# A change to a kernel

A Trainium2 kernel in raw Bass for eight cores. Each change is traced through the code before it is run; then its result is given, and at the end why.

## The inputs

From the reference program:

~~~python
D_MODEL = 1024
BATCH = 8
SEQ = 2048
DEPTH = 2
HEAD_DIM = 64
CONV_CH = D_MODEL // 4
LRU_WIDTH = D_MODEL // 4
LRU_HEADS = LRU_WIDTH // HEAD_DIM
ATT_WIDTH = D_MODEL // 2
ATT_HEADS = ATT_WIDTH // HEAD_DIM
D_MIX = CONV_CH + LRU_WIDTH + ATT_WIDTH
D_IN_PROJ = 2 * CONV_CH + 2 * LRU_WIDTH + 3 * ATT_WIDTH
IN_SPLITS = (CONV_CH, 2 * CONV_CH, 2 * CONV_CH + LRU_WIDTH, 2 * CONV_CH + 2 * LRU_WIDTH,
             2 * CONV_CH + 2 * LRU_WIDTH + ATT_WIDTH, 2 * CONV_CH + 2 * LRU_WIDTH + 2 * ATT_WIDTH)
CONV_KERNEL = 31
LRU_CONV_KERNEL = 4
LRU_C = 8.0
DILATED_PATTERNS = ((128, 1), (512, 4), (2048, 16))
ROPE_THETA = 10000.0
N_MEM = 256
MEM_HEADS = 4
MEM_HEAD_DIM = D_MODEL // MEM_HEADS
D_FF = 2816
FFN_CONV_KERNEL = 3
EPS = 1e-6
def setup_inputs(seed: int = 0) -> dict:
    key = jax.random.key(seed)
    ks = iter(jax.random.split(key, 40))
    L = DEPTH
    f32 = jnp.float32
    def nrm(shape, fan_in):
        return jax.random.normal(next(ks), shape, f32) * (fan_in ** -0.5)
    def gain(shape):
        return 1.0 + 0.05 * jax.random.normal(next(ks), shape, f32)
    def bias(shape):
        return 0.02 * jax.random.normal(next(ks), shape, f32)
    x = jax.random.normal(next(ks), (BATCH, SEQ, D_MODEL), f32)
    mem = jax.random.normal(next(ks), (BATCH, N_MEM, D_MODEL), f32)
    u = jax.random.uniform(next(ks), (L, LRU_WIDTH), f32, 0.9, 0.999)
    a0 = u ** (1.0 / LRU_C)
    lru_lambda = jnp.log(a0) - jnp.log1p(-a0)
    blk = LRU_WIDTH // LRU_HEADS
    return {
        "x": x,
        "mem": mem,
        "g_mix_pre": gain((L, D_MODEL)),
        "w_in": nrm((L, D_MODEL, D_IN_PROJ), D_MODEL),
        "conv_w": nrm((L, CONV_KERNEL, CONV_CH), CONV_KERNEL),
        "conv_b": bias((L, CONV_CH)),
        "conv_ln_g": gain((L, CONV_CH)),
        "conv_ln_b": bias((L, CONV_CH)),
        "lru_conv_w": nrm((L, LRU_CONV_KERNEL, LRU_WIDTH), LRU_CONV_KERNEL),
        "lru_conv_b": bias((L, LRU_WIDTH)),
        "lru_w_a": nrm((L, LRU_HEADS, blk, blk), blk),
        "lru_b_a": bias((L, LRU_WIDTH)),
        "lru_w_i": nrm((L, LRU_HEADS, blk, blk), blk),
        "lru_b_i": bias((L, LRU_WIDTH)),
        "lru_lambda": lru_lambda,
        "w_out": nrm((L, D_MIX, D_MODEL), D_MIX),
        "g_mix_post": gain((L, D_MODEL)),
        "g_mem_pre": gain((L, D_MODEL)),
        "g_mem_kv": gain((L, D_MODEL)),
        "w_mem_q": nrm((L, D_MODEL, D_MODEL), D_MODEL),
        "w_mem_kv": nrm((L, D_MODEL, 2 * D_MODEL), D_MODEL),
        "w_mem_o": nrm((L, D_MODEL, D_MODEL), D_MODEL),
        "g_mem_post": gain((L, D_MODEL)),
        "g_ffn_pre": gain((L, D_MODEL)),
        "w_up": nrm((L, D_MODEL, 2 * D_FF), D_MODEL),
        "ffn_conv_w": nrm((L, FFN_CONV_KERNEL, 2 * D_FF), FFN_CONV_KERNEL),
        "ffn_conv_b": bias((L, 2 * D_FF)),
        "w_down": nrm((L, D_FF, D_MODEL), D_FF),
        "g_ffn_post": gain((L, D_MODEL)),
    }
~~~

## The kernel

This version passes the check below. Parts that the changes do not touch are left out, as marked.

~~~python
import contextlib
import numpy as np
import concourse.bass as bass
import concourse.mybir as mybir
from concourse.bass_utils import run_bass_kernel_spmd
F32 = mybir.dt.float32
BF16 = mybir.dt.bfloat16
AF = mybir.ActivationFunctionType
ALU = mybir.AluOpType
S = 2048
D = 1024
NL = 2
TB = 512
NTB = 4
NMEM = 256
DFF = 2816
NGC = 22
HT = 1024
EPS = 1e-6
NCORES = 8
PC = {}
_o = 0
for _n, _w in [("g_mix_pre", 8), ("g_mix_post", 8), ("g_mem_pre", 8), ("g_mem_kv", 8), ("g_mem_post", 8),
               ("g_ffn_pre", 8), ("g_ffn_post", 8), ("conv_w", 62), ("conv_b", 2), ("conv_ln_g", 2),
               ("conv_ln_b", 2), ("lru_conv_w", 8), ("lru_conv_b", 2), ("lru_b_a", 2), ("lru_b_i", 2),
               ("lru_lambda", 2), ("ffn_conv_w", 132), ("ffn_conv_b", 44)]:
    PC[_n] = _o
    _o += _w
NPAR = _o
W_IN_EXT = 3584
SEMAPHORES = ["setup_sp", "setup_pool", "consts", "stage", "full", "sq", "rs", "h", "x", "y", "ynorm", "ws0", "ws1",
              "ws2", "ws3", "wv", "gw", "csn0", "csn1", "ones_v", "rope", "q", "k", "kperm", "vt", "va", "va_b", "pexp", "pmask",
              "acc", "accl", "rinv0", "rinv1", "attn", "diag", "glu_s", "glu", "conv", "convc", "lnm", "lns", "cat_a", "bx", "bg",
              "lam", "u", "ub", "gate", "decay", "beta", "lru", "memx", "memsq", "memrs", "memn", "km", "vm", "qm", "pm",
              "den", "om", "yp", "halo", "ug", "tap", "glu_f", "g", "wd0", "wd1", "yf", "out"]
def tbs(tb):
    return slice(tb * TB, (tb + 1) * TB)
class Book:
    def __init__(self, handles, past):
        self.handles, self.past = handles, past
        self.count = {s: 0 for s in handles}
        self.spot = {}
        self.seen = {}
        self.bank_of, self.in_bank, self.n_tiles = {}, {}, 0
    def hit(self, sem, *events, by=1):
        self.count[sem] += by
        for e in events:
            self.spot[e] = (sem, self.count[sem])
        return self.handles[sem], by
    def due(self, engine, *events):
        args = []
        for e in events:
            if self.past is None:
                continue
            sem, value = self.past.spot[e]
            if self.seen.get((engine, sem), 0) < value:
                self.seen[(engine, sem)] = value
                args.append((self.handles[sem], value))
        return args
    def open_tile(self, tile):
        b = self.n_tiles % 8
        self.n_tiles += 1
        before = self.in_bank.get(b)
        self.in_bank[b] = tile
        self.bank_of[tile] = b
        return b, [("emptied", before)] if before is not None else []
    def bank(self, tile):
        return self.bank_of[tile] if self.past is None else self.past.bank_of[tile]
class Weights:
    def __init__(self):
        self.order = []
        for l in range(NL):
            for p in range(4):
                self.order += [("in", l, 8 + 4 * p + i) for i in range(4)]
            for ch in range(2):
                self.order += [("in", l, ch), ("in", l, 2 + ch)]
            for ch in range(2):
                self.order += [("in", l, 4 + ch), ("in", l, 6 + ch)]
            self.order += [("out", l, tp, oc) for tp in range(2) for oc in range(8)]
            self.order += [("mkv", l, oc) for oc in range(16)]
            self.order += [("mq", l, oc) for oc in range(8)]
            self.order += [("mo", l, tp, oc) for tp in range(2) for oc in range(8)]
            for half in range(2):
                self.order += [("up", l, half, gc, which) for gc in range(NGC) for which in range(2)]
        self.index = {w: n for n, w in enumerate(self.order)}
    def slot(self, w):
        return self.index[w] % 4
def program(nc, bk, wts, dr, sb, ps):
    X, H, PAR, MSK, ONES, IDENT, CST = (sb[n] for n in ("X", "H", "PAR", "MSK", "ONES", "IDENT", "CST"))
    SQ, RS, WS, CSN = (sb[n] for n in ("SQ", "RS", "WS", "CSN"))
    CAT, VA, FS, BS, WV, PT, GW = (sb[n] for n in ("CAT", "VA", "FS", "BS", "WV", "PT", "GW"))
    RT = FS[:, 3, 32:32 + S].rearrange("p (a t) -> p a t", a=4)
    ACC = [FS[:, 0, 32:32 + S], FS[:, 1, 32:32 + S]]
    R2 = FS[:, 2, 32:32 + S]
    QT, KT = BS[:, 0, :], BS[:, 1, :]
    KTPF = FS[:, 3, 32:32 + S].bitcast(BF16).rearrange("p (a t) -> p a t", a=2)
    KTP = [KTPF[:, 0, :], KTPF[:, 1, :]]
    VTF = SQ.rearrange("p a t -> p (a t)")
    UPB = FS[:, 0, :].bitcast(BF16).rearrange("p (c t) -> p c t", c=2)
    AC = [FS[:, 1, 32:32 + S], FS[:, 2, 32:32 + S]]
    SGT = FS[:, 3, 32:32 + 2 * TB].rearrange("p (a t) -> p a t", a=2)
    DGS = [BS.rearrange("p s t -> p (s t)")[:, 0:31 * 128].rearrange("p (j n) -> p j n", j=31),
           CAT[:, 2:4, :].rearrange("p c t -> p (c t)")[:, 0:31 * 128].rearrange("p (j n) -> p j n", j=31)]
    BXP = FS[:, 0, :]
    T1, U, T2, T3 = (FS[:, i, 32:32 + S] for i in range(4))
    UB, BG = BS[:, 0, :], BS[:, 1, :]
    YT = FS.rearrange("p s t -> p (s t)")[:, 0:16 * TB].rearrange("p (c q t) -> p c q t", c=8, q=2)
    QM, MT, MN, KM, VM, PM, DN, YT2 = (sb[n] for n in ("QM", "MT", "MN", "KM", "VM", "PM", "DN", "YT2"))
    G, WD, YP, UG, YFA, HALO = (sb[n] for n in ("G", "WD", "YP", "UG", "YFA", "HALO"))
    HFL = H.rearrange("p c t -> p (c t)")
    HF = HFL[:, 0:8 * HT].rearrange("p (c t) -> p c t", c=8)
    YFB = HFL[:, 8 * HT:16 * HT].bitcast(F32).rearrange("p (c t) -> p c t", c=8)
    YF = [YFA, YFB]
    SQF = SQ.rearrange("p a t -> p (a t)").bitcast(F32).rearrange("p (a t) -> p a t", a=2)
    EPSAP, ONEAP = CST[:, 0:1], CST[:, 1:2]
    def par(l, name, i=0):
        c = PC[name] + i
        return PAR[:, l, c:c + 1]
    def gate(eng, e, n):
        if eng in ("pe", "act", "dve"):
            e.drain().then_inc(bk.handles["stage"], 1)
        e.wait_ge(bk.handles["stage"], 3 * n)
    STAGES = 6
    def pe_norm(pe, nm, width=TB, chunks=8):
        b, emptied = bk.open_tile(("norm", nm))
        for c in range(chunks):
            for w in bk.due("pe", ("sq", nm, c), *(emptied if c == 0 else [])):
                pe.wait_ge(*w)
            mm = pe.matmul(ps[b][:, 0:width], ONES, SQ[:, c % 4, 0:width], start=c == 0, stop=c == chunks - 1)
            mm.then_inc(*bk.hit("full", ("sq_used", nm, c), *([("full", ("norm", nm))] if c == chunks - 1 else [])))
    def act_norm(act, nm, src, made, before, ri, width=TB, div=D):
        for c in range(8):
            for w in bk.due("act", made(c), *([("sq_used", nm, c - 4)] if c >= 4 else before)):
                act.wait_ge(*w)
            act.activation(out=SQ[:, c % 4, 0:width], in_=src(c), func=AF.Square).then_inc(*bk.hit("sq", ("sq", nm, c)))
        act_rs(act, nm, ri, width, div)
    def act_rs(act, nm, ri, width=TB, div=D):
        b = bk.bank(("norm", nm))
        for w in bk.due("act", ("full", ("norm", nm)), *rs_before(nm)):
            act.wait_ge(*w)
        act.activation(out=RS[:, ri, 0:width], in_=ps[b][:, 0:width], func=AF.Ln, bias=EPSAP, scale=1.0 / div).then_inc(
            *bk.hit("rs", ("rs_ln", nm), ("emptied", ("norm", nm))))
        for w in bk.due("act", ("rs_ln", nm)):
            act.wait_ge(*w)
        act.activation(out=RS[:, ri, 0:width], in_=RS[:, ri, 0:width], func=AF.Exp, scale=-0.5).then_inc(
            *bk.hit("rs", ("rs", nm)))
    NORMS = []
    for l_ in range(NL):
        NORMS += [(l_, "mix_pre", tb) for tb in range(NTB)]
        NORMS += [(l_, "ln", tb) for tb in range(NTB)]
        NORMS += [(l_, "mix_post", tb) for tb in range(NTB)] + [(l_, "mem_pre", tb) for tb in range(NTB)]
        NORMS += [(l_, "kv", 0)]
        NORMS += [(l_, "mem_post", tb) for tb in range(NTB)]
        NORMS += [(l_, "ffn_pre", 0), (l_, "ffn_pre", 1), (l_, "ffn_pre", 2), (l_, "ffn_pre", 3)]
        NORMS += [(l_, "ffn_post", tb) for tb in range(NTB)]
    order = []
    for l_ in range(NL):
        mine = [n for n in NORMS if n[0] == l_]
        late = [(l_, "ffn_pre", 2), (l_, "ffn_pre", 3)]
        posts = [(l_, "ffn_post", 0), (l_, "ffn_post", 1)]
        order += [n for n in mine if n not in late and n[1] != "ffn_post"] + late + posts + [(l_, "ffn_post", 2), (l_, "ffn_post", 3)]
    RI = {n: i % 2 for i, n in enumerate(order)}
    PRED = {n: order[i - 2] for i, n in enumerate(order) if i >= 2}
    def rs_before(nm):
        return [("rs_used", PRED[nm])] if nm in PRED else []
    def x_made(l, kind, c, tb):
        if kind == "mix_pre":
            return ("x_in",) if l == 0 else ("x", (l - 1, "ffn_post", tb), c)
        if kind == "mem_pre":
            return ("x", (l, "mix_post", tb), c)
        return ("x", (l, "mem_post", tb), c)
    def act_pre(act, l, kind, tb):
        nm = (l, kind, tb)
        act_norm(act, nm, lambda c: X[:, c, tbs(tb)], lambda c: x_made(l, kind, c, tb), sq_before(nm), RI[nm])
    def sq_before(nm):
        l, kind, tb = nm
        if kind == "mix_pre" and tb == 0 and l == 0:
            return [("consts",)]
        i = order.index(nm)
        prev = order[i - 1]
        chunks = 4 if prev[1] == "ln" else 8
        ev = [("sq_used", prev, c) for c in range(chunks - 4, chunks)]
        if kind in ("ffn_post", "ffn_pre") and (kind, tb) in (("ffn_pre", 2), ("ffn_post", 2)):
            ev += [("g", l, tb // 2 if kind == "ffn_post" else 0, NGC - 1, tq) for tq in range(2)]
        return ev
    def dve_pre(dve, l, kind, tb, dst):
        nm = (l, kind, tb)
        for c in range(8):
            for w in bk.due("dve", ("rs", nm), ("consts",), x_made(l, kind, c, tb), *h_free(nm, c)):
                dve.wait_ge(*w)
            ins = dve.scalar_tensor_tensor(out=dst(c), in0=X[:, c, tbs(tb)], scalar=par(l, "g_" + kind, c),
                                           in1=RS[:, RI[nm], :], op0=ALU.mult, op1=ALU.mult)
            ins.then_inc(*bk.hit("h", ("h", l, kind, c, tb), *([("rs_used", nm)] if c == 7 else [])))
    def h_free(nm, c):
        l, kind, tb = nm
        if kind == "ffn_pre" and tb >= 2:
            return [("full", ("up", l, 0, NGC - 1, 1, tq)) for tq in range(2)]
        return []
    def act_post(act, l, kind, tb, ysrc):
        nm = (l, kind, tb)
        act_norm(act, nm, ysrc, lambda c: ("y", l, kind, c, tb), sq_before(nm), RI[nm])
    def dve_post(dve, l, kind, tb, ysrc):
        nm = (l, kind, tb)
        for c in range(8):
            for w in bk.due("dve", ("rs", nm), ("y", l, kind, c, tb)):
                dve.wait_ge(*w)
            dve.scalar_tensor_tensor(out=ysrc(c), in0=ysrc(c), scalar=par(l, "g_" + kind, c), in1=RS[:, RI[nm], :],
                                     op0=ALU.mult, op1=ALU.mult).then_inc(
                *bk.hit("ynorm", ("ynorm", nm, c), *([("rs_used", nm)] if c == 7 else [])))
            for w in bk.due("dve", ("ynorm", nm, c)):
                dve.wait_ge(*w)
            dve.tensor_tensor(out=X[:, c, tbs(tb)], in0=X[:, c, tbs(tb)], in1=ysrc(c), op=ALU.add).then_inc(
                *bk.hit("x", ("x", nm, c), ("y_used", l, kind, c, tb)))
    def pe_proj(pe, tile, w, rhs, events, used=False, extra=()):
        b, emptied = bk.open_tile(tile)
        s = wts.slot(w)
        for kc in range(8):
            for x in bk.due("pe", *((("w", w), *emptied, *extra) if kc == 0 else ()), *events(kc)):
                pe.wait_ge(*x)
            mm = pe.matmul(ps[b][:, :], WS[:, s, kc, :], rhs(kc), start=kc == 0, stop=kc == 7)
        mm.then_inc(*bk.hit("full", ("full", tile), *([("w_used", w)] if used else [])))
    def pool_weight(pool, w, src):
        n = wts.index[w]
        if n >= 4:
            for x in bk.due("pool", ("w_used", wts.order[n - 4])):
                pool.wait_ge(*x)
        pool.dma_start(out=WS[:, n % 4, :, :], in_=src).then_inc(*bk.hit("ws%d" % (n % 4), ("w", w), by=16))
    def h_rhs(tb):
        return lambda kc: H[:, kc, tbs(tb)]
    def h_events(l, kind, tb):
        return lambda kc: [("h", l, kind, kc, tb)]
    def pe_proj_out(pe, l, wname, kind, rhs_of, made):
        for tp in range(2):
            for oc in range(8):
                for tq in range(2):
                    tb = 2 * tp + tq
                    pe_proj(pe, (kind, l, oc, tb), (wname, l, tp, oc), lambda kc: rhs_of(kc, tb),
                            lambda kc: made(kc, tb), used=tq == 1)
            for tq in range(2):
                pe_norm(pe, (l, kind, 2 * tp + tq))
    def act_proj_out(act, l, kind, ytile):
        for tp in range(2):
            for oc in range(8):
                for tq in range(2):
                    tb = 2 * tp + tq
                    tile = (kind, l, oc, tb)
                    for w in bk.due("act", ("full", tile), *([("y_used", l, kind, oc, tb - 2)] if tp else [])):
                        act.wait_ge(*w)
                    act.copy(out=ytile[:, oc, tq, :], in_=ps[bk.bank(tile)][:, :]).then_inc(
                        *bk.hit("y", ("y", l, kind, oc, tb), ("emptied", tile)))
            for tq in range(2):
                act_post(act, l, kind, 2 * tp + tq, lambda c: ytile[:, c, tq, :])
    def dve_proj_out(dve, l, kind, ytile):
        for tp in range(2):
            for tq in range(2):
                dve_post(dve, l, kind, 2 * tp + tq, lambda c: ytile[:, c, tq, :])
    def groups(pat):
        if pat == 0:
            return list(range(8))
        if pat == 1:
            return [(r, g) for r in range(4) for g in range(2)]
        return list(range(4))
    UNITS = [(pat, hh, g) for pat in range(3) for hh in range(2) for g in groups(pat)]
    PT_OF = {u: i % 4 for i, u in enumerate(UNITS)}
    def unit_width(u):
        pat, hh, g = u
        if pat == 0:
            return 512 if g < 7 else 384
        if pat == 1:
            return 512 if g[1] < 1 else 384
        return 512
    def pv_tile(l, p, u):
        pat, hh, g = u
        return ("pv", l, p, pat, hh, g // 2 if pat == 0 else (g[0] if pat == 1 else g))
    def pv_last(u):
        pat, hh, g = u
        return g % 2 == 1 if pat == 0 else (g[1] == 1 if pat == 1 else True)
    def pt_free(l, p, i):
        return [("pv_done", l, p, UNITS[i - 4])] if i >= 4 else ([("pv_done", l, p - 1, UNITS[i - 4 + len(UNITS)])] if p else [])
    def pe_scores(pe, l, p, u):
        pat, hh, g = u
        tile = ("score", l, p, u)
        b, emptied = bk.open_tile(tile)
        pb = slice(64 * hh, 64 * hh + 64)
        parts = []
        if pat == 0:
            for jj in range(2):
                j = 2 * g + jj
                nq = 256 if j < 15 else 128
                parts.append((256 * jj, nq, KT, slice(128 * j, 128 * j + 128), slice(128 * j, 128 * j + nq)))
        elif pat == 1:
            r, g2 = g
            for jj in range(2):
                m = 2 * g2 + jj
                nq = 256 if m < 3 else 128
                parts.append((256 * jj, nq, KTP[0], slice(512 * r + 128 * m, 512 * r + 128 * m + 128),
                              slice(512 * m + r, min(512 * (m + 2), S), 4)))
# ... lines 298 to 336 left out
    def pe_vt(pe, l, p):
        for tb in range(NTB):
            tile = ("vt", l, p, tb)
            b, emptied = bk.open_tile(tile)
            for kc in range(8):
                for w in bk.due("pe", *((("wv", l, p), *emptied) if kc == 0 else ())):
                    pe.wait_ge(*w)
                mm = pe.matmul(ps[b][:, :], WV[:, kc, :], H[:, kc, tbs(tb)], start=kc == 0, stop=kc == 7)
            mm.then_inc(*bk.hit("full", ("full", tile), *([("wv_used", l, p)] if tb == 3 else [])))
    def vt_cols(pat, blk):
        if pat == 0:
            return slice(128 * blk, 128 * blk + 128)
        if pat == 1:
            r, m = blk // 4, blk % 4
            return slice(512 * m + r, 512 * (m + 1), 4)
        return slice(blk, S, 16)
    def pe_va(pe, l, p, pat):
        for g4 in range(4):
            tile = ("va", l, p, pat, g4)
            b, emptied = bk.open_tile(tile)
            for w in bk.due("pe", ("ident",), *emptied, *[("vt", l, p, tb) for tb in range(NTB)]):
                pe.wait_ge(*w)
            for j in range(4):
                mm = pe.matmul(ps[b][:, 128 * j:128 * j + 128], VTF[:, vt_cols(pat, 4 * g4 + j)], IDENT, start=True, stop=True)
            mm.then_inc(*bk.hit("full", ("full", tile)))
    def v_before(l, p, pat):
        if pat == 2:
            return [("pv_done", l, p, [u for u in UNITS if u[0] == 0][-1])]
        if p == 0:
            return [("ones_v", l)]
        last = UNITS[-1] if pat == 0 else [u for u in UNITS if u[0] == 1][-1]
        return [("pv_done", l, p - 1, last)]
    def act_vt(act, l, p):
        for tb in range(NTB):
            tile = ("vt", l, p, tb)
            before = [("full", ("va", l, p - 1, 2, g4)) for g4 in range(4)] if p else []
            for w in bk.due("act", ("full", tile), *before):
                act.wait_ge(*w)
            act.copy(out=SQ[:, tb, :], in_=ps[bk.bank(tile)][:, :]).then_inc(*bk.hit("vt", ("vt", l, p, tb), ("emptied", tile)))
    def act_va(act, l, p, pat):
        for g4 in range(4):
            tile = ("va", l, p, pat, g4)
            psv = ps[bk.bank(tile)][:, :].rearrange("p (j c) -> p j c", j=4)
            for w in bk.due("act", ("full", tile), *v_before(l, p, pat)):
                act.wait_ge(*w)
            act.copy(out=VA[:, pat % 2, 4 * g4:4 * g4 + 4, 0, 0:64], in_=psv[:, :, 0:64]).then_inc(
                *bk.hit("va", ("va", l, p, pat, 0), ("va_half", tile)))
    def dve_va(dve, l, p, pat):
        for g4 in range(4):
            tile = ("va", l, p, pat, g4)
            psv = ps[bk.bank(tile)][:, :].rearrange("p (j c) -> p j c", j=4)
            for w in bk.due("dve", ("va_half", tile), *v_before(l, p, pat)):
                dve.wait_ge(*w)
            dve.tensor_copy(out=VA[:, pat % 2, 4 * g4:4 * g4 + 4, 1, 64:128], in_=psv[:, :, 64:128]).then_inc(
                *bk.hit("va_b", ("va", l, p, pat, 1), ("emptied", tile)))
# ... lines 392 to 413 left out
    def act_attention(act, l):
        for p in range(4):
            for i, dst in enumerate(KTP):
                n = (4, 16)[i]
                for w in bk.due("act", *[("k", l, p, tb) for tb in range(NTB)], *[("q", l, p, tb) for tb in range(NTB)]):
# ... lines 419 to 421 left out
            late = None
            for i, u in enumerate(UNITS):
                if i == 0:
                    act_vt(act, l, p)
# ... lines 426 to 449 left out
    def act_pv(act, l, p, u):
        pat, hh, g = u
        if pat == 0 and pv_last(u):
            tile = pv_tile(l, p, u)
            for w in bk.due("act", ("full", tile), *([("attn", l, p - 1, hh)] if p else [])):
                act.wait_ge(*w)
            act.copy(out=ACC[hh][:, tbs(g // 2)], in_=ps[bk.bank(tile)][:, :]).then_inc(
                *bk.hit("acc", ("acc0", l, p, hh, g // 2), ("emptied", tile)))
# ... lines 458 to 472 left out
    def dve_attention(dve, l):
        for p in range(4):
# ... lines 475 to 489 left out
            late = None
            for i, u in enumerate(UNITS):
                if i == 0:
                    dve_va(dve, l, p, 0)
# ... lines 494 to 512 left out
    def pool_attention(pool, l):
        for a in range(4):
            pool.dma_start(out=GW[:, a, :], in_=dr["gw"][l, a]).then_inc(*bk.hit("gw", ("gw", l), by=16))
        pool.memset(VA.rearrange("p b k h c -> p (b k h c)"), 1.0).then_inc(*bk.hit("ones_v", ("ones_v", l)))
        for p in range(4):
            for i in range(4):
                w = ("in", l, 8 + 4 * p + i)
                if not (l and p == 0 and i < 3):
                    pool_weight(pool, w, dr["w_in"][l, w[2]])
            for w in bk.due("pool", *([("wv_used", l, p - 1)] if p else [])):
                pool.wait_ge(*w)
            pool.dma_start(out=WV[:, :, :], in_=dr["w_in"][l, 24 + p]).then_inc(*bk.hit("wv", ("wv", l, p), by=16))
# ... lines 525 to 667 left out
                    *bk.hit("bg", ("bg", l, ch), ("emptied", tile)))
            for w in bk.due("act", ("u", l, ch, 3)):
                act.wait_ge(*w)
            act.copy(out=UB, in_=U).then_inc(*bk.hit("ub", ("ub", l, ch)))
            for tb in range(NTB):
                for a, dst in ((0, T1), (1, T3)):
                    tile = ("lru", l, ch, tb, a)
                    for w in bk.due("act", ("full", tile)):
                        act.wait_ge(*w)
                    act.activation(out=dst[:, tbs(tb)], in_=ps[bk.bank(tile)][:, :], func=AF.Sigmoid,
                                   bias=par(l, ("lru_b_a", "lru_b_i")[a], ch), scale=1.0).then_inc(
                        *bk.hit("gate", ("gate", l, ch, a), ("emptied", tile)))
            for w in bk.due("act", ("lam", l), ("gate", l, ch, 0)):
                act.wait_ge(*w)
            act.activation(out=T2, in_=T1, func=AF.Exp, scale=CST[:, 4 + ch:5 + ch]).then_inc(*bk.hit("decay", ("decay", l, ch)))
            act.activation(out=T1, in_=T1, func=AF.Exp, scale=CST[:, 6 + ch:7 + ch]).then_inc(*bk.hit("beta", ("a2", l, ch)))
            for w in bk.due("act", ("a2", l, ch)):
                act.wait_ge(*w)
            act.activation(out=T1, in_=T1, func=AF.Sqrt, bias=ONEAP, scale=-1.0).then_inc(*bk.hit("beta", ("beta", l, ch)))
    def dve_lru(dve, l):
        dve.memset(BXP[:, 0:32], 0.0).then_inc(*bk.hit("u", ("bpad", l)))
        for w in bk.due("dve", ("lam_l", l)):
            dve.wait_ge(*w)
        dve.tensor_scalar(out=CST[:, 6:8], in0=CST[:, 4:6], scalar1=-16.0, scalar2=None, op0=ALU.mult, op1=ALU.bypass)
        dve.tensor_scalar(out=CST[:, 4:6], in0=CST[:, 4:6], scalar1=-8.0, scalar2=None, op0=ALU.mult, op1=ALU.bypass).then_inc(
            *bk.hit("u", ("lam", l)))
        for ch in range(2):
            for w in bk.due("dve", ("bpad", l), *[("bx", l, ch, tb) for tb in range(NTB)]):
                dve.wait_ge(*w)
            dve.tensor_scalar(out=U, in0=BXP[:, 29:29 + S], scalar1=par(l, "lru_conv_w", 4 * ch), scalar2=par(l, "lru_conv_b", ch),
                              op0=ALU.mult, op1=ALU.add).then_inc(*bk.hit("u", ("u", l, ch, 0)))
            for j in range(1, 4):
                for w in bk.due("dve", ("u", l, ch, j - 1)):
                    dve.wait_ge(*w)
                dve.scalar_tensor_tensor(out=U, in0=BXP[:, 29 + j:29 + j + S], scalar=par(l, "lru_conv_w", 4 * ch + j), in1=U,
                                         op0=ALU.mult, op1=ALU.add).then_inc(*bk.hit("u", ("u", l, ch, j)))
            for w in bk.due("dve", ("gate", l, ch, 1)):
                dve.wait_ge(*w)
            dve.tensor_tensor(out=T3, in0=T3, in1=U, op=ALU.mult).then_inc(*bk.hit("lru", ("iu", l, ch)))
            for w in bk.due("dve", ("iu", l, ch), ("beta", l, ch), ("decay", l, ch)):
                dve.wait_ge(*w)
            dve.tensor_tensor(out=T3, in0=T3, in1=T1, op=ALU.mult).then_inc(*bk.hit("lru", ("biu", l, ch)))
            for w in bk.due("dve", ("biu", l, ch)):
                dve.wait_ge(*w)
            dve.tensor_tensor_scan(out=T1, data0=T2, data1=T3, initial=0.0, op0=ALU.mult, op1=ALU.add).then_inc(
                *bk.hit("lru", ("scan", l, ch)))
            for w in bk.due("dve", ("scan", l, ch), ("bg", l, ch)):
                dve.wait_ge(*w)
            dve.tensor_tensor(out=CAT[:, 2 + ch, :], in0=T1, in1=BG, op=ALU.mult).then_inc(*bk.hit("lru", ("cat", l, 2 + ch, 0)))
    CROSS = [(hd, tb) for hd in range(4) for tb in range(NTB)]
    def pe_mem(pe, l):
        pe_norm(pe, (l, "kv", 0), width=NMEM)
        for oc in range(8):
            tile = ("km", l, oc)
            b, emptied = bk.open_tile(tile)
            w_ = ("mkv", l, oc)
            for kc in range(8):
                for w in bk.due("pe", ("w", w_), *emptied, ("memn", l, kc)):
                    pe.wait_ge(*w)
                mm = pe.matmul(ps[b][:, 0:NMEM], WS[:, wts.slot(w_), kc, :], MN[:, kc, :], start=kc == 0, stop=kc == 7)
            mm.then_inc(*bk.hit("full", ("full", tile), ("w_used", w_)))
        for n in range(8):
            tile = ("vm", l, n)
            b, emptied = bk.open_tile(tile)
            w_ = ("mkv", l, 8 + n)
            for w in bk.due("pe", ("w", w_), *emptied):
                pe.wait_ge(*w)
            for mt in range(2):
                for kc in range(8):
                    mm = pe.matmul(ps[b][:, 128 * mt:128 * mt + 128], MN[:, kc, 128 * mt:128 * mt + 128], WS[:, wts.slot(w_), kc, :],
                                   start=kc == 0, stop=kc == 7)
            mm.then_inc(*bk.hit("full", ("full", tile), ("w_used", w_)))
        for oc in range(8):
            for tb in range(NTB):
                pe_proj(pe, ("qm", l, oc, tb), ("mq", l, oc), h_rhs(tb), h_events(l, "mem_pre", tb), used=tb == 3)
        late = None
        for u in CROSS:
            pe_cross_scores(pe, l, u)
            if late is not None:
                pe_cross_values(pe, l, late)
            late = u
        pe_cross_values(pe, l, late)
    def pe_cross_scores(pe, l, u):
        hd, tb = u
        for mt in range(2):
            tile = ("cs", l, u, mt)
            b, emptied = bk.open_tile(tile)
            for dc in range(2):
                for w in bk.due("pe", *emptied, ("km", l, 2 * hd + dc), ("qm", l, 2 * hd + dc, tb)):
                    pe.wait_ge(*w)
                mm = pe.matmul(ps[b][:, :], KM[:, 2 * hd + dc, 128 * mt:128 * mt + 128], QM[:, 2 * hd + dc, tbs(tb)], start=dc == 0, stop=dc == 1)
            mm.then_inc(*bk.hit("full", ("full", tile)))
    def pe_cross_values(pe, l, u):
        hd, tb = u
        i = 2 * CROSS.index(u)
        tile = ("cd", l, u)
        b, emptied = bk.open_tile(tile)
        for mt in range(2):
            for w in bk.due("pe", *emptied, ("pm", l, u, mt)):
                pe.wait_ge(*w)
            mm = pe.matmul(ps[b][:, :], ONES, PM[:, (i + mt) % 4, :], start=mt == 0, stop=mt == 1)
        mm.then_inc(*bk.hit("full", ("full", tile)))
        for dc in range(2):
            tile = ("co", l, u, dc)
            b, emptied = bk.open_tile(tile)
            for mt in range(2):
                for w in bk.due("pe", *emptied, *[("vm", l, n) for n in range(8)]):
                    pe.wait_ge(*w)
                mm = pe.matmul(ps[b][:, :], VM[:, mt, 256 * hd + 128 * dc:256 * hd + 128 * dc + 128], PM[:, (i + mt) % 4, :],
                               start=mt == 0, stop=mt == 1)
            mm.then_inc(*bk.hit("full", ("full", tile)))
    def act_mem(act, l):
        nm = (l, "kv", 0)
        act_norm(act, nm, lambda c: MT[:, c, :], lambda c: ("memx", l), sq_before(nm), RI[nm], width=NMEM)
        for oc in range(8):
            tile = ("km", l, oc)
            for w in bk.due("act", ("full", tile)):
                act.wait_ge(*w)
            act.copy(out=KM[:, oc, :], in_=ps[bk.bank(tile)][:, 0:NMEM]).then_inc(*bk.hit("km", ("km", l, oc), ("emptied", tile)))
        for n in range(8):
            tile = ("vm", l, n)
            for w in bk.due("act", ("full", tile)):
                act.wait_ge(*w)
            act.copy(out=VM[:, :, 128 * n:128 * n + 128], in_=ps[bk.bank(tile)][:, 0:256].rearrange("p (m c) -> p m c", m=2)).then_inc(
                *bk.hit("vm", ("vm", l, n), ("emptied", tile)))
        for oc in range(8):
            for tb in range(NTB):
                tile = ("qm", l, oc, tb)
                for w in bk.due("act", ("full", tile)):
                    act.wait_ge(*w)
                act.copy(out=QM[:, oc, tbs(tb)], in_=ps[bk.bank(tile)][:, :]).then_inc(*bk.hit("qm", ("qm", l, oc, tb), ("emptied", tile)))
        late = None
        for u in CROSS:
            i = 2 * CROSS.index(u)
            for mt in range(2):
                tile = ("cs", l, u, mt)
                before = [("full", ("co", l, CROSS[i // 2 - 2], dc)) for dc in range(2)] if i >= 4 else []
                for w in bk.due("act", ("full", tile), *before):
                    act.wait_ge(*w)
                act.activation(out=PM[:, (i + mt) % 4, :], in_=ps[bk.bank(tile)][:, :], func=AF.Exp, scale=1.0 / 16.0).then_inc(
                    *bk.hit("pm", ("pm", l, u, mt), ("emptied", tile)))
            if late is not None:
                act_cross_den(act, l, late)
            late = u
        act_cross_den(act, l, late)
    def act_cross_den(act, l, u):
        i = CROSS.index(u)
        tile = ("cd", l, u)
        for w in bk.due("act", ("full", tile), *([("om", l, CROSS[i - 2], 1)] if i >= 2 else [])):
            act.wait_ge(*w)
        act.activation(out=DN[:, i % 2, :], in_=ps[bk.bank(tile)][:, :], func=AF.Ln).then_inc(*bk.hit("den", ("den_ln", l, u), ("emptied", tile)))
        for w in bk.due("act", ("den_ln", l, u)):
            act.wait_ge(*w)
        act.activation(out=DN[:, i % 2, :], in_=DN[:, i % 2, :], func=AF.Exp, scale=-1.0).then_inc(*bk.hit("den", ("den", l, u)))
    def dve_mem(dve, l):
        nm = (l, "kv", 0)
        for c in range(8):
            for w in bk.due("dve", ("rs", nm), ("memx", l)):
                dve.wait_ge(*w)
            dve.scalar_tensor_tensor(out=MN[:, c, :], in0=MT[:, c, :], scalar=par(l, "g_mem_kv", c), in1=RS[:, RI[nm], 0:NMEM],
                                     op0=ALU.mult, op1=ALU.mult).then_inc(*bk.hit("memn", ("memn", l, c), *([("rs_used", nm)] if c == 7 else [])))
        for u in CROSS:
            hd, tb = u
            for dc in range(2):
                tile = ("co", l, u, dc)
                for w in bk.due("dve", ("full", tile), ("den", l, u)):
                    dve.wait_ge(*w)
                dve.tensor_tensor(out=QM[:, 2 * hd + dc, tbs(tb)], in0=ps[bk.bank(tile)][:, :], in1=DN[:, CROSS.index(u) % 2, :],
                                  op=ALU.mult).then_inc(*bk.hit("om", ("om", l, u, dc), ("emptied", tile)))
    UP = [(gc, which) for gc in range(NGC) for which in range(2)]
    UPT = [(gc, which, tq) for gc, which in UP for tq in range(2)]
    def gate_buf(gc, tq):
        return SQF[:, tq, :] if gc % 2 == 1 else UG[:, 0, tq, :]
    def ug_buf(gc, which, tq):
        return UG[:, 1, tq, :] if which else gate_buf(gc, tq)
    def second(i, n):
        for j, (gc, which, tq) in enumerate(UPT):
            if j + (2 if which == 0 else 1) == i:
                yield UPT[j]
    def seconds():
        wait, out = [], []
        for i, t in enumerate(UPT):
            wait.append((i + (2 if t[1] == 0 else 1), t))
            ready = []
            while wait and wait[0][0] <= i:
                ready.append(wait.pop(0)[1])
            out.append(ready)
        return out, [t for _, t in wait]
    SECOND, TAIL = seconds()
    def pe_ffn(pe, l, half):
        for gc, which in UP:
            w_ = ("up", l, half, gc, which)
            for tq in range(2):
                pe_proj(pe, ("up", l, half, gc, which, tq), w_, lambda kc: HF[:, kc, tq * TB:(tq + 1) * TB],
                        lambda kc: [("h", l, "ffn_pre", kc, 2 * half + tq)], used=tq == 1)
        for oc in range(8):
            if half == 0 and oc == 2:
                for tb in (2, 3):
                    pe_norm(pe, (l, "ffn_pre", tb))
            n = 8 * half + oc
            for tq in range(2):
                tile = ("down", l, half, oc, tq)
                b, emptied = bk.open_tile(tile)
                for gc in range(NGC):
                    for w in bk.due("pe", *((("wd", l, n), *emptied) if gc == 0 else ()), ("g", l, half, gc, tq)):
                        pe.wait_ge(*w)
                    mm = pe.matmul(ps[b][:, :], WD[:, n % 2, gc, :], G[:, gc, tq * TB:(tq + 1) * TB], start=gc == 0, stop=gc == NGC - 1)
                mm.then_inc(*bk.hit("full", ("full", tile), *([("wd_used", l, n)] if tq else [])))
        for tq in range(2):
            pe_norm(pe, (l, "ffn_post", 2 * half + tq))
    def act_ffn(act, l, half):
        for i, (gc, which, tq) in enumerate(UPT):
            cc = gc + NGC * which
            tile = ("up", l, half, gc, which, tq)
            b = bk.bank(tile)
            prev = [("tap", l, half, gc - 1, which, tq, 1)] if gc else ([("tap", l, 0, NGC - 1, which, tq, 1)] if half else [])
            for w in bk.due("act", ("full", tile), *prev):
                act.wait_ge(*w)
            act.copy(out=YP[:, which, tq, 2:2 + TB], in_=ps[b][:, :]).then_inc(*bk.hit("yp", ("yp", tile)))
            if tq == 1:
                for w in bk.due("act", ("yp", ("up", l, half, gc, which, 0))):
                    act.wait_ge(*w)
                act.copy(out=YP[:, which, 1, 0:2], in_=YP[:, which, 0, TB:TB + 2]).then_inc(*bk.hit("halo", ("halo", tile)))
                if half == 0:
                    for w in bk.due("act", ("yp", tile)):
                        act.wait_ge(*w)
                    act.copy(out=HALO[:, cc, :], in_=YP[:, which, 1, TB:TB + 2]).then_inc(*bk.hit("halo", ("halo_kept", l, cc)))
            elif half == 1:
                for w in bk.due("act", ("halo_kept", l, cc)):
                    act.wait_ge(*w)
                act.copy(out=YP[:, which, 0, 0:2], in_=HALO[:, cc, :]).then_inc(*bk.hit("halo", ("halo", tile)))
            if which:
                free = [("g", l, half, gc - 1, tq)] if gc else ([("g", l, 0, NGC - 1, tq)] if half else [])
            elif gc >= 2:
                free = [("g", l, half, gc - 2, tq)]
            elif half:
                free = [("g", l, 0, NGC - 2 + gc, tq)]
                if gc == 1:
                    free += [("sq_used", (l, "ffn_post", 1), c) for c in range(4, 8)]
            elif gc == 1:
                free = [("sq_used", (l, "ffn_pre", 1), c) for c in range(4, 8)]
            else:
                free = []
            for w in bk.due("act", *free):
                act.wait_ge(*w)
            act.activation(out=ug_buf(gc, which, tq), in_=ps[b][:, :], func=AF.Identity, bias=par(l, "ffn_conv_b", cc),
                           scale=par(l, "ffn_conv_w", 3 * cc + 2)).then_inc(*bk.hit("ug", ("ug", tile), ("emptied", tile)))
            for t in SECOND[i]:
                act_gelu(act, l, half, t)
        for t in TAIL:
            act_gelu(act, l, half, t)
        for oc in range(8):
            if half == 0 and oc == 2:
                for tb in (2, 3):
                    act_pre(act, l, "ffn_pre", tb)
            for tq in range(2):
                tile = ("down", l, half, oc, tq)
                before = [("y_used", l, "ffn_post", oc, tq)] if half else []
                for w in bk.due("act", ("full", tile), *before):
                    act.wait_ge(*w)
                act.copy(out=YF[tq][:, oc, :], in_=ps[bk.bank(tile)][:, :]).then_inc(
                    *bk.hit("yf", ("y", l, "ffn_post", oc, 2 * half + tq), ("emptied", tile)))
        for tq in range(2):
            act_post(act, l, "ffn_post", 2 * half + tq, lambda c: YF[tq][:, c, :])
    def act_gelu(act, l, half, t):
        gc, which, tq = t
        if which:
            return
        for w in bk.due("act", ("tap", l, half, gc, 0, tq, 1)):
            act.wait_ge(*w)
        act.activation(out=gate_buf(gc, tq), in_=gate_buf(gc, tq), func=AF.Gelu_apprx_tanh).then_inc(
            *bk.hit("glu_f", ("gelu", l, half, gc, tq)))
    def dve_ffn(dve, l, half):
        if half == 0:
            for which in range(2):
                dve.memset(YP[:, which, 0, 0:2], 0.0).then_inc(*bk.hit("tap", ("halo", ("up", l, 0, 0, which, 0))))
        for i, (gc, which, tq) in enumerate(UPT):
            cc = gc + NGC * which
            tile = ("up", l, half, gc, which, tq)
            ug = ug_buf(gc, which, tq)
            halo = ("halo", ("up", l, 0, 0, which, 0)) if tq == 0 and half == 0 else ("halo", tile)
            for j in range(2):
                for w in bk.due("dve", ("ug", tile), ("yp", tile), halo, *([("tap", l, half, gc, which, tq, 0)] if j else [])):
                    dve.wait_ge(*w)
                dve.scalar_tensor_tensor(out=ug, in0=YP[:, which, tq, j:j + TB], scalar=par(l, "ffn_conv_w", 3 * cc + j), in1=ug,
                                         op0=ALU.mult, op1=ALU.add).then_inc(*bk.hit("tap", ("tap", l, half, gc, which, tq, j)))
            for t in SECOND[i]:
                dve_gate(dve, l, half, t)
        for t in TAIL:
            dve_gate(dve, l, half, t)
        if half == 0:
            for tb in (2, 3):
                dve_pre(dve, l, "ffn_pre", tb, lambda c: HF[:, c, (tb % 2) * TB:(tb % 2 + 1) * TB])
        for tq in range(2):
            dve_post(dve, l, "ffn_post", 2 * half + tq, lambda c: YF[tq][:, c, :])
    def dve_gate(dve, l, half, t):
        gc, which, tq = t
        if not which:
            return
        before = [("full", ("down", l, 0, 7, tq))] if half and gc == 0 else []
        for w in bk.due("dve", ("gelu", l, half, gc, tq), ("tap", l, half, gc, 1, tq, 1), *before):
            dve.wait_ge(*w)
        dve.tensor_tensor(out=G[:, gc, tq * TB:(tq + 1) * TB], in0=gate_buf(gc, tq), in1=UG[:, 1, tq, :], op=ALU.mult).then_inc(
            *bk.hit("g", ("g", l, half, gc, tq)))
    def pool_ffn(pool, l, half):
        for gc, which in UP:
            w_ = ("up", l, half, gc, which)
            if not (half == 0 and wts.index[w_] - wts.index[("up", l, 0, 0, 0)] < 3):
                pool_weight(pool, w_, dr["w_up"][l, gc + NGC * which])
        for oc in range(8):
            n = 8 * half + oc
            for w in bk.due("pool", *([("wd_used", l, n - 2)] if n >= 2 else [])):
                pool.wait_ge(*w)
            pool.dma_start(out=WD[:, n % 2, :, :], in_=dr["w_dn"][l, oc]).then_inc(*bk.hit("wd%d" % (n % 2), ("wd", l, n), by=16))
    with nc.Block() as block:
        @block.tensor
        def _(pe):
            for l in range(NL):
                g0 = STAGES * l
                for tb in range(NTB):
                    for w in bk.due("pe", ("consts",)):
                        pe.wait_ge(*w)
                    pe_norm(pe, (l, "mix_pre", tb))
                pe_attention(pe, l)
                gate("pe", pe, g0 + 1)
                pe_conv(pe, l)
                gate("pe", pe, g0 + 2)
                pe_lru(pe, l)
                gate("pe", pe, g0 + 3)
                pe_proj_out(pe, l, "out", "mix_post", lambda kc, tb: CAT[:, kc, tbs(tb)], lambda kc, tb: [])
                for tb in range(NTB):
                    pe_norm(pe, (l, "mem_pre", tb))
                gate("pe", pe, g0 + 4)
                pe_mem(pe, l)
                gate("pe", pe, g0 + 5)
                pe_proj_out(pe, l, "mo", "mem_post", lambda kc, tb: QM[:, kc, tbs(tb)], lambda kc, tb: [])
                for tb in (0, 1):
                    pe_norm(pe, (l, "ffn_pre", tb))
                for half in range(2):
                    if half == 0:
                        gate("pe", pe, g0 + 6)
                    pe_ffn(pe, l, half)
        @block.scalar
        def _(act):
            for l in range(NL):
                g0 = STAGES * l
                for tb in range(NTB):
                    act_pre(act, l, "mix_pre", tb)
                act_attention(act, l)
                gate("act", act, g0 + 1)
                act_conv(act, l)
                gate("act", act, g0 + 2)
                act_lru(act, l)
                gate("act", act, g0 + 3)
# ... lines 1022 to 1097 left out
        def _(sp):
# ... lines 1099 to 1111 left out
            for c in range(8):
                for w in bk.due("sp", *[("x", (NL - 1, "ffn_post", tb), c) for tb in range(NTB)]):
                    sp.wait_ge(*w)
                sp.dma_start(out=dr["outT"][c * 128:(c + 1) * 128, :], in_=X[:, c, :]).then_inc(*bk.hit("out", ("out",), by=16))
            sp.wait_ge(bk.handles["out"], 8 * 16)
def sbuf_map(nc):
    base = -(-nc.sbuf_base // 64) * 64
    t, at = {}, {}
    def put(name, shape, dtype, offset):
        n = int(np.prod(shape[1:])) * (4 if dtype == F32 else 2)
        t[name] = nc.alloc_sbuf_tensor_at(name, shape, dtype, offset=offset)[:]
        at[name] = offset
        return offset + n
# ... lines 1125 to 1160 left out
def build_once(past):
    nc = bass.Bass("TRN2", target_bir_lowering=False)
    dr = {}
    for name, shape in (("xT", [D, S]), ("memT", [D, NMEM]), ("par", [NL, 128, NPAR]), ("w_in", [NL, W_IN_EXT // 128, 128, 8, 128]),
# ... lines 1165 to 1168 left out
        dr[name] = nc.dram_tensor(name, shape, F32, kind="ExternalInput").ap()
    dr["outT"] = nc.dram_tensor("outT", [D, S], F32, kind="ExternalOutput").ap()
    with contextlib.ExitStack() as es:
        sb = sbuf_map(nc)
        ps = [es.enter_context(nc.psum_tensor("ps%d" % i, [128, TB], F32)) for i in range(8)]
        handles = {s: es.enter_context(nc.semaphore("s_" + s)) for s in SEMAPHORES}
        bk = Book(handles, past)
        program(nc, bk, Weights(), dr, sb, ps)
    return nc, bk
def build():
    _, past = build_once(None)
    nc, _ = build_once(past)
    return nc
# ... lines 1182 to 1196 left out
def _prep_shared(inp):
# ... lines 1198 to 1209 left out
    def vec(name, v, nch):
        par[:, :, PC[name]:PC[name] + nch] = f(v).reshape(NL, nch, 128).transpose(0, 2, 1)
# ... lines 1212 to 1230 left out
    def tile_w(w):
        L_, K_, N_ = w.shape
        return np.ascontiguousarray(w.reshape(L_, K_ // 128, 128, N_ // 128, 128).transpose(0, 3, 2, 1, 4))
# ... lines 1234 to 1254 left out
~~~

## The check

Each version is built for the chip and then run in the instruction-level simulator with its race detector on. The run must end, and the outputs must be finite and agree with the reference within bounds. A version can fail by a data race, a semaphore race, a deadlock, NaN or inf, wrong values, a read of memory that it has not written, or a refusal by the build. The simulator fills memory that was never written with NaN and refuses most reads of bytes that still belong to an earlier tile. The race detector takes semaphore waits and drains, with what follows from them, as order. Queue order serves between TensorE's matmuls and transposes, except in the row-tile case below; on another engine it does not order a compute instruction's write after an earlier compute instruction's read, whatever the distance. It also counts as data races, when nothing orders them, two engines on one PSUM bank and 32-partition quadrant, reads included; two matmuls from different row tiles of one tiling mode into one bank and quadrant; and two Pool instructions in which different Q7 cores both read or both write the same 16 partitions, the cores being counted from each operand's start partition. A wait on an engine's compute instruction covers its earlier compute instructions. Most reads of SBUF or PSUM bytes last written under another tensor's name are refused, padding included.

## Change 1, to the kernel above

~~~diff
--- before.py
+++ after.py
@@ -119,7 +119,7 @@
     def gate(eng, e, n):
         if eng in ("pe", "act", "dve"):
             e.drain().then_inc(bk.handles["stage"], 1)
-        e.wait_ge(bk.handles["stage"], 3 * n)
+        pass
     STAGES = 6
     def pe_norm(pe, nm, width=TB, chunks=8):
         b, emptied = bk.open_tile(("norm", nm))
~~~

### Trace

1. The diff has one hunk. In `gate`, `e.wait_ge(bk.handles["stage"], 3 * n)` becomes `pass`. The drain with `then_inc` on semaphore `stage` stays for pe, act and dve. No buffer, bank, shape or index changes; what goes is the wait between stages at every printed `gate(...)` call, six per layer on PE.

2. What the gate did: PE, ACT and DVE each added 1 per stage, so `3 * n` meant that all three had drained stage n. With `pass`, an engine's drain finishes only its own earlier work. PE's drain says nothing about DVE. Each cross-stage dependency must now be carried by a `bk.due` event.

3. Could the loss cause a deadlock? Only a wait was removed, and nothing printed still waits on `stage`. Drains depend on their own engine alone. No new wait cycle appears.

4. PSUM across stages: `open_tile` returns `("emptied", before)` for the bank's earlier tile, and `pe_proj` waits on it. The eight-bank rotation does not depend on the gate, so bank reuse by these calls stays guarded.

5. LRU to output projection. PE runs `gate("pe", pe, g0 + 3)` and then `pe_proj_out(pe, l, "out", "mix_post", lambda kc, tb: CAT[:, kc, tbs(tb)], lambda kc, tb: [])`. The `made` function is empty, so CAT has no event of its own. Which waits remain for the first tile, ("mix_post", 0, 0, 0)? At kc=0 there are `("w", w)` and `emptied`; kc=1 to 7 have none.

6. The writer of chunk 3 is `dve.tensor_tensor(out=CAT[:, 2 + ch, :], in0=T1, in1=BG, op=ALU.mult)` at ch=1, which hits `("cat", l, 3, 0)` on semaphore `lru`. Before it, DVE runs U, `iu`, `biu` and a scan, the later ones waiting on ACT's `gate`, `beta` and `decay`. PE at kc=3 reads `CAT[:, 3, 0:512]`. Does one of PE's waits imply the cat write?

7. The weight wait: `pool_weight` waits on `("w_used", wts.order[n - 4])`. For ("out",0,0,0) the entry four places earlier is ("in",0,4), released by a PE projection in the LRU stage. That is PE progress and not DVE's product.

8. The bank wait: the LRU gate tiles `("lru", l, ch, tb, a)` are emptied by ACT's Sigmoid. The body of pe_lru is left out, so the exact predecessor in each bank is not visible. The printed emptiers in this stage's tail are ACT's Sigmoids, and all of them precede what DVE needs: for ch=1, DVE multiplies T3 only after `("gate", l, 1, 1)`, then waits for `beta`, then scans, then writes CAT. A Sigmoid that emptied a bank therefore comes before the cat write and cannot cover it.

9. Middle trip: by oc=4 the ninth mix_post tile waits for ACT's copy of the first, event `y`. In `act_proj_out` at tp=0 that copy waits only for `("full", tile)`. ACT's queue holds the last Sqrt before it, but Sqrt precedes the cat write too. So the tp=0 reads of CAT chunk 3, 16 tiles in all, lack any ordering after DVE's write. The scan over 2048 elements is still ahead of that write, so PE can readily overtake it.

10. What do those bytes hold meanwhile? `DGS[1]` takes 3968 of the 4096 columns of CAT 2:4, so an early read gets convolution diagonals. The access is in bounds and of the same tensor, so the plain finding is a read and a write with no order between them.

11. Cross attention to `mo`, also with an empty `made`: the last eight tiles before it are cs15, cs15, cd14, co14, co14, cd15, co15, co15. The opening of the last co15 already waits for the second co13 to be emptied by `om`, which covers tb=0 and 1. The first eight `mo` tiles then wait for co14 and co15 to be emptied, which covers tb=2 and 3 before tp=1. This edge holds without the gate.

12. Attention to convolution to LRU reuses FS and BS under several views. The bodies of act_conv, dve_conv, pe_conv and much of LRU are left out, as is sbuf_map, so overlaps there are not judged.

13. Weighing: the certain fault on printed lines is PE reading `CAT[:, 3, :]` against DVE's final LRU product, the gate having been its only order. The Trainium skill's overview of the architecture says that engines run in parallel and meet only through semaphores. Early reuse in unseen code could show first, and most likely also as a data race; a stale-tile read or a semaphore race in a reused counter is the lesser possibility. The forecast is a data race.

Verdict before the run: it fails with a data race (chance of passing: 2 in 100).

### Result

The version failed with a data race.

~~~text
RaceCondition: Single-core race (core 0)
WRITE(MT_64) without proper synchronization with prior op READ(FS_57) that updates s_rinv0 to 64, but this WRITE only waited on s_rinv0 >= 48. Both are SDMA packets (numbered per (queue, engine) ring, over the whole run, in the order their producers registered them): prior is packets on HWDGE queue of SP (qSPDynamicHW) engines 0,1,2,3,4,5,6,7,8,9,10,11,12,13,14,15 (#48 on engine 0); current is packets on HWDGE queue of SP (qSPDynamicHW) engines 0,1,2,3,4,5,6,7,8,9,10,11,12,13,14,15 (#50 on engine 0): the two DMAs spray these bytes over their engines differently (or the simulator does not know  [cut]
Prior Instruction I-27528 :  SP DMACopy out=[dt.float32@FS_57_set+4192:[[8320, 64], [1, 2048]]] in=[dt.float32@FS_57_set+532512:[[8320, 64], [1, 2048]]] queue=qSPDynamicHW mode=Copy oob_is_err=True cce_op=AluOpType.bypass single_packet=False ant_dge_precooked=False  update:S[s_rinv0]+=16
Current Instruction I-27532 :  SP DMACopy out=[dt.float32@MT_64_set:[[2048, 128], [1, 256]]] in=[dt.float32@memT_set:[[256, 128], [1, 256]]] queue=qSPDynamicHW mode=Copy oob_is_err=True cce_op=AluOpType.bypass single_packet=False ant_dge_precooked=True  update:S[s_memx]+=16
~~~

## Why change 1 failed

Another version passed the same check. Against the failing version:

~~~diff
--- before.py
+++ after.py
@@ -119,7 +119,7 @@
     def gate(eng, e, n):
         if eng in ("pe", "act", "dve"):
             e.drain().then_inc(bk.handles["stage"], 1)
-        pass
+        e.wait_ge(bk.handles["stage"], 3 * n)
     STAGES = 6
     def pe_norm(pe, nm, width=TB, chunks=8):
         b, emptied = bk.open_tile(("norm", nm))
@@ -840,10 +840,6 @@
         return SQF[:, tq, :] if gc % 2 == 1 else UG[:, 0, tq, :]
     def ug_buf(gc, which, tq):
         return UG[:, 1, tq, :] if which else gate_buf(gc, tq)
-    def second(i, n):
-        for j, (gc, which, tq) in enumerate(UPT):
-            if j + (2 if which == 0 else 1) == i:
-                yield UPT[j]
     def seconds():
         wait, out = [], []
         for i, t in enumerate(UPT):
~~~

The line that causes it is `pass` in `gate`, which replaced `e.wait_ge(bk.handles["stage"], 3 * n)`. The views of one stage share SBUF bytes with tensors of another, and that wait ordered the hand-over.

The message names SP's load of `MT` from `memT` (I-27532) against the SP copy I-27528. The copy reads FS at element 532512 = 64 × 8320 + 32: partitions 64 to 127, first slot, the `ACC[0]` view. It writes element 4192 = 2 × 2080 + 32, the `R2` view. It raises `s_rinv0` to 64, the fourth 16. The load carries order only from `s_rinv0` >= 48, so the fourth copy may still be reading when `MT` lands on those bytes. The overlap comes from the message; `sbuf_map` and the SP calls are left out.

Hunk 1 restores the wait and cures it; hunk 2 only deletes the helper `second`, which no printed line calls. Likely SP then waits for the drains of DVE, which had itself consumed the fourth copy; those lines are left out.

The rule is the skill's DMA page: two DMAs from one queue are unordered across the SDMA engines, and the full completion count orders them. The message says that the two spray these bytes over their engines differently, or that the simulator does not know; the rest is cut. A chip could be harmed as well, as the copy's source bytes may be overwritten before it reads them (not run).

The trace in hindsight. Step 2 decided it: without the wait, every cross-stage dependency must be carried by some event, not necessarily its own, or by the engine's own drain. The pair it followed, PE reading `CAT[:, 3, :]` against DVE's last product, is not the pair reported. The reported one is SP's `MT` load over FS, met earlier, in an overlap that step 12 could not judge because `sbuf_map` is left out, as are the SP lines, which it does not mention; step 13 allowed for such an earlier reuse.

Recounts agree: 31 × 128 = 3968, 16 tiles at tp=0, and the eight cross tiles of step 11.

Steps 8 and 13 rest on the left-out pe_lru. The result does not settle the CAT fault, since the run stopped earlier. The passing version does not have it, because its gate waits for DVE's drain.

To carry over. When a stage wait is removed from a kernel whose tensors reuse SBUF across stages, check each next-stage DMA load as well as the compute reads: its only order against an earlier DMA still reading those bytes may be that wait, since sharing a queue gives none across the SDMA engines.
